# A change to a kernel

A Trainium2 kernel in Tile. Each change is traced through the code before it is run; then its result is given, and at the end why.

## The inputs

From the reference program:

~~~python
D_MODEL = 1024
BATCH = 1
SEQ = 256
DEPTH = 1
N_MIXERS = 2
EPS = 1e-6
ATT_Q_HEADS = 16
ATT_KV_HEADS = 4
ATT_GROUP = ATT_Q_HEADS // ATT_KV_HEADS
ATT_HEAD_DIM = 64
WINDOW = 128
ATT_BLOCK = 128
REL_BUCKETS = 32
REL_MAX_DIST = 128
RET_HEADS = 4
RET_QK_DIM = D_MODEL // RET_HEADS
RET_V_DIM = 2 * RET_QK_DIM
RET_CHUNK = 128
ROPE_BASE = 10000.0
FFN_HIDDEN = -(-8 * D_MODEL // (3 * 256)) * 256
DEPTH_2 = 2
GRID_W = 64
CTX_LEN = 256
LN_EPS = 1e-5
HEAD_DIM = 64
N_HEADS_A = D_MODEL // (2 * HEAD_DIM)
V_DIM = 2 * HEAD_DIM
QK_W = N_HEADS_A * 2 * HEAD_DIM
V_W = N_HEADS_A * V_DIM
ATTN_OUT = V_W
ATTN_SCALE = HEAD_DIM ** -0.5
Q_BLOCK = 128
ROPE_AXIS_PAIRS = HEAD_DIM // 4
CHUNK = 128
SGU_GROUPS = 4
SGU_W = D_MODEL // 2
SGU_GC = SGU_W // SGU_GROUPS
AB_IN = 2 * QK_W + V_W + 2 * SGU_W
AB_OUT = ATTN_OUT + SGU_W
AB_SPLITS = [QK_W, 2 * QK_W, 2 * QK_W + V_W, 2 * QK_W + V_W + SGU_W]
POOL_WINDOWS = (2, 4, 8, 16)
N_POOL_GROUPS = len(POOL_WINDOWS)
P_HEADS = 8
def setup_inputs(seed=0):
    out = dict(first_inputs(seed))
    for name, value in second_inputs(seed + 1).items():
        if name != "x":
            out[name + "_2"] = value
    return out
def setup_inputs(seed=0):
    import zlib
    import numpy as np
    out = dict(_drawn_inputs(seed))
    spreads = {}
    factors = {'att_sink': 64.0,
     'mix_norm_pre': 3.535,
     'mix_norm_post': 2.702,
     'ffn_norm_post': 3.246,
     'ada_b_2': 2.995,
     'diff_lam_2': 5.476,
     'diff_norm_g_2': 23.652,
     'sgu_ln_g_2': 22.225,
     'sgu_ln_b_2': 45.488,
     'sgu_b_2': 7.431,
     'pool_scale_2': 4.878}
    for name, (base, spread) in spreads.items():
        noise = np.random.default_rng([zlib.crc32(name.encode()), seed]).standard_normal(out[name].shape)
        drawn = base * np.exp(spread * noise) if base else spread * noise
        out[name] = __import__('jax').numpy.asarray(drawn.astype(out[name].dtype))
    for name, factor in factors.items():
        out[name] = (out[name] * factor).astype(out[name].dtype)
    return out
~~~

## The kernel

This version passes the check below. Parts that the changes do not touch are left out, as marked.

~~~python
import math
from contextlib import ExitStack
import numpy as np
import concourse.bass as bass
import concourse.tile as tile
from concourse import mybir
from concourse._compat import with_exitstack
F32 = mybir.dt.float32
F32R = mybir.dt.float32r
F16 = mybir.dt.float16
I32 = mybir.dt.int32
U32 = mybir.dt.uint32
AF = mybir.ActivationFunctionType
OP = mybir.AluOpType
AX = mybir.AxisListType.X
P = 128
D = 1024
KD = 8
NTOK = 256
FFT = 22
# ... lines 21 to 24 left out
NEG = -3.0e38
GSC = 16384.0
PAIRS = [(a, 16 // (a + 1)) for a in range(16)]
NCAND = sum(n for _, n in PAIRS)
C_MPRE, C_MPOST, C_FPRE, C_FPOST = 0, 8, 16, 24
C_AB1, C_AB2 = 32, 80
# ... lines 31 to 35 left out
@with_exitstack
def tile_two_blocks(ctx: ExitStack, tc: tile.TileContext, t: dict, taps=None):
    nc = tc.nc
# ... lines 39 to 52 stand in the diff
    p_dr = ctx.enter_context(tc.tile_pool(name="dr", bufs=1, space=bass.MemoryType.DRAM))
    def tap(name, src, view=None):
        if name in taps:
            nc.sync.dma_start(out=taps[name] if view is None else view(taps[name]), in_=src)
    def tap_acc(name, acc):
        if name in taps:
            for i in range(4):
                y = s1(512)
                nc.vector.tensor_copy(out=y, in_=acc[i])
                tap(name, y, lambda a, i=i: a[i // 2 * P:i // 2 * P + P, i % 2 * 512:i % 2 * 512 + 512])
    def mm(shape):
        n = int(np.prod(shape[1:]))
        b = ps_mm.tile([P, 512], F32, tag="mm", name="mm")
        v = b[:, 0:n]
        if len(shape) == 3:
            v = v.rearrange("p (a b) -> p a b", b=shape[2])
        return v
    def acc_tile():
        return [mm([P, 512]) for _ in range(4)]
    def t4(n=1024, dt=F32):
        b = p_t4.tile([P, 1024], F32, tag="t4", name="t4")
        if dt != F32:
            b = b.bitcast(dt)
        return b[:, 0:n]
# ... lines 77 to 81 left out
    def big(dt=F32):
        return p_big.tile([P, 4096], dt, tag="big", name="big")
    def big_T(dt, n=16):
        b = big(dt).rearrange("p (k n) -> p k n", n=NTOK)
# ... lines 86 to 92 stand in the diff
    nc.sync.dma_start(out=c_row, in_=t["c"].partition_broadcast(P))
    nc.sync.dma_start(out=cols, in_=t["cols"])
    nc.sync.dma_start(out=kst, in_=t["kst"])
# ... lines 96 to 111 left out
    def load(src, shape=None):
        r = p_raw.tile([P, 1024], F32, tag="raw", name="raw")
        v = r if shape is None else r.rearrange(shape[0], **shape[1])
        nc.sync.dma_start(out=v, in_=src)
        return r
    def split(r, lo_eng=None):
        hi = p_hi.tile([P, 1024], F32R, tag="hi", name="hi")
        lo = p_lo.tile([P, 1024], F32R, tag="lo", name="lo")
        nc.scalar.activation(out=hi, in_=r, func=AF.Copy)
        (lo_eng or nc.vector).tensor_tensor(out=lo, in0=r, in1=hi.bitcast(F32), op=OP.subtract)
        return hi, lo
    def hilo(src, hi, lo, lo_eng=None):
        nc.scalar.activation(out=hi, in_=src, func=AF.Copy)
        (lo_eng or nc.vector).tensor_tensor(out=lo, in0=src, in1=hi.bitcast(F32), op=OP.subtract)
    def mm3(out, pairs):
        n = len(pairs)
        for i, (sh, sl, mh, ml) in enumerate(pairs):
# ... lines 129 to 131 left out
    def gemm_t(out, wh, wl, hT):
        wh = wh.rearrange("p (k c) -> p k c", c=P)
        wl = wl.rearrange("p (k c) -> p k c", c=P)
        mm3(out, [(wh[:, k, :], wl[:, k, :], hT[0][:, k, :], hT[1][:, k, :]) for k in range(KD)])
    def gemm_n(acc, sT, wh, wl, first, last):
        sh, sl = sT
        for hf in range(2):
            o = acc[hf * 2:hf * 2 + 2]
            w = [slice(c * 512, c * 512 + 512) for c in range(2)]
            tk = slice(hf * P, hf * P + P)
            for c in range(2):
                nc.tensor.matmul(o[c], lhsT=sh[:, tk], rhs=wh[:, w[c]], start=first, stop=False)
            for c in range(2):
                nc.tensor.matmul(o[c], lhsT=sh[:, tk], rhs=wl[:, w[c]], start=False, stop=False)
            for c in range(2):
                nc.tensor.matmul(o[c], lhsT=sl[:, tk], rhs=wh[:, w[c]], start=False, stop=last)
    def silu_row(row):
        nc.scalar.activation(out=row, in_=row, func=AF.Silu)
        return row
    mods = [const.tile([P, 48], F32, name=f"mod{i}") for i in range(4)]
    def ada(w, row, mod, bcol, chunks):
        for j in chunks:
            r = load(w[j])
            nc.vector.scalar_tensor_tensor(out=r, in0=r, scalar=1.0, in1=row, op0=OP.mult, op1=OP.mult,
                                           accum_out=mod[:, j:j + 1])
            if j % 8 == 7:
                s = slice(j - 7, j + 1)
                nc.vector.tensor_tensor(out=mod[:, s], in0=mod[:, s], in1=cols[:, bcol + j - 7:bcol + j + 1],
                                        op=OP.add)
            yield
    pending = []
    def pump(n):
        while n > 0 and pending:
            try:
                next(pending[0])
                n -= 1
            except StopIteration:
                pending.pop(0)
    def drain():
        pump(10 ** 6)
    def row_of(col8):
        out = t4()
        for q in range(2):
            b = mm([P, 4, P])
            for i in range(4):
                nc.tensor.matmul(b[:, i, :], lhsT=col8[:, q * 4 + i:q * 4 + i + 1].to_broadcast([P, P]), rhs=ident,
                                 start=True, stop=True)
            nc.scalar.activation(out=out[:, q * 512:q * 512 + 512], in_=b.rearrange("p a b -> p (a b)"), func=AF.Copy)
        return out
    def row_dma(src):
        r = t4()
        nc.sync.dma_start(out=r, in_=src.partition_broadcast(P))
        return r
    def cmul(a, b):
        o = p_sm.tile([P, 8], F32, tag="c8", name="c8")
        nc.vector.tensor_tensor(out=o, in0=a, in1=b, op=OP.mult)
        return o
    def fold(sc, sh, g=None, b=None):
        s = p_sm.tile([P, 8], F32, tag="c8", name="c8")
        if g is None:
            nc.vector.tensor_scalar(out=s, in0=sc, scalar1=1.0, scalar2=None, op0=OP.add)
            return s, sh
        nc.vector.scalar_tensor_tensor(out=s, in0=sc, scalar=1.0, in1=g, op0=OP.add, op1=OP.mult)
        if b is None:
            return s, sh
        o = p_sm.tile([P, 8], F32, tag="c8", name="c8")
        nc.vector.scalar_tensor_tensor(out=o, in0=sc, scalar=1.0, in1=b, op0=OP.add, op1=OP.mult)
        nc.vector.tensor_tensor(out=o, in0=o, in1=sh, op=OP.add)
        return s, o
    def to_T(src, sc, sh, dst, tapname=None):
        for q in range(4):
            b = mm([P, 2, NTOK])
            for i in range(2):
                dc = q * 2 + i
                for hf in range(2):
                    nc.tensor.transpose(b[:, i, hf * P:hf * P + P], src[:, hf, dc * P:dc * P + P], ident)
            f = s1(512).rearrange("p (a b) -> p a b", b=NTOK)
            for i in range(2):
                dc = q * 2 + i
                nc.vector.tensor_scalar(out=f[:, i, :], in0=b[:, i, :], scalar1=sc[:, dc:dc + 1],
                                        scalar2=sh[:, dc:dc + 1], op0=OP.mult, op1=OP.add)
            if tapname:
                tap(tapname, f, lambda a, q=q: a[:, q * 2:q * 2 + 2, :])
            s = slice(q * 2, q * 2 + 2)
            hilo(f, dst[0][:, s, :], dst[1][:, s, :])
        return dst
# ... lines 218 to 225 stand in the diff
            nc.scalar.activation(out=s1(512), in_=chunks[i], func=AF.Square, accum_out=ss[:, i:i + 1])
        s4 = ss.rearrange("p (a b) -> p a b", b=2)
        r = sm(2)
        nc.vector.tensor_tensor(out=r, in0=s4[:, :, 0], in1=s4[:, :, 1], op=OP.add)
        rsqrt(r, r, EPS, 1.0 / D)
        return r
    def chunks_of(x):
        return [x[:, i // 2, (i % 2) * 512:(i % 2) * 512 + 512] for i in range(4)]
    def rms_nat(src, dst):
        r = rms_scale(chunks_of(src))
# ... lines 236 to 242 stand in the diff
            tmp = s1(512)
# ... lines 244 to 250 stand in the diff
                tmp = s1(512)
                nc.vector.tensor_tensor(out=tmp, in0=acc[i], in1=grow[:, (i % 2) * 512:(i % 2) * 512 + 512], op=OP.mult)
                nc.vector.scalar_tensor_tensor(out=xc[i], in0=xc[i], scalar=ALPHA, in1=tmp, op0=OP.mult, op1=OP.add)
            mv = ln_stats(X[:, hf, :])
            nc.vector.tensor_scalar(out=n_out[:, hf, :], in0=X[:, hf, :], scalar1=mv[0], scalar2=mv[1],
                                    op0=OP.subtract, op1=OP.mult)
        for hf in range(2):
            tmp = t4()
            nc.gpsimd.tensor_tensor(out=tmp, in0=n_out[:, hf, :], in1=lgrow, op=OP.mult)
            nc.gpsimd.tensor_tensor(out=X[:, hf, :], in0=tmp, in1=lbrow, op=OP.add)
    def ln_stats(src):
        n = src.shape[-1]
        k = n // 512
        st = p_sm.tile([P, 2, 6], F32, tag="st", name="st")
        for i in range(k):
            nc.vector.bn_stats(out=st[:, i, :], in_=src[:, i * 512:i * 512 + 512])
# ... lines 267 to 271 left out
    crow = silu_row(c_row)
    mod1 = mods[0]
    for _ in ada(t["ada1"], crow, mod1, C_AB1, range(0, 16)):
        pass
    rb = const.tile([32, 16], F32, name="rb")
    nc.sync.dma_start(out=rb, in_=t["rel_bias"])
    oh = t4(512)
    nc.sync.dma_start(out=oh[0:32, :], in_=t["relhot"][0:32, :])
    msk = t4(512)
    nc.sync.dma_start(out=msk[0:16, :], in_=t["relhot"][32:48, :])
    b = mm([P, 512])
    nc.tensor.matmul(b[0:16, :], lhsT=rb, rhs=oh[0:32, :], start=True, stop=True)
    nc.vector.tensor_tensor(out=msk[0:16, :], in0=b[0:16, :], in1=msk[0:16, :], op=OP.add)
    btab = p_dr.tile([16, 512], F32, name="btab")
    nc.sync.dma_start(out=btab, in_=msk[0:16, :])
    biases = [big()[:, 0:8 * 384].rearrange("p (h k) -> p h k", k=384) for _ in range(2)]
    bt = btab[:, :]
    for i in range(2):
        nc.sync.dma_start(out=biases[i], in_=bass.AP(tensor=bt.tensor, offset=bt.offset + 8 * i * 512,
# ... lines 291 to 300 stand in the diff
    kT = B2[:, 2048:2560].rearrange("p (j n) -> p j n", n=NTOK)
    vR = B2[:, 2560:3072].rearrange("p (s c) -> p s c", c=NTOK)
    kv = B2[:, 3072:4096].rearrange("p (s c) -> p s c", c=512)
    acc = [mm([P, 512]) for _ in range(2)]
    for k2 in range(4):
        wh, wl = split(load(t["att_kv"][k2]))
        for kk in range(2):
            k = k2 * 2 + kk
            w = slice(kk * 512, kk * 512 + 512)
            for hf in range(2):
                o = acc[hf]
                tk = slice(hf * P, hf * P + P)
                nc.tensor.matmul(o, lhsT=hT[0][:, k, tk], rhs=wh[:, w], start=(k == 0), stop=False)
                nc.tensor.matmul(o, lhsT=hT[0][:, k, tk], rhs=wl[:, w], start=False, stop=False)
                nc.tensor.matmul(o, lhsT=hT[1][:, k, tk], rhs=wh[:, w], start=False, stop=(k == 7))
    for hf in range(2):
        nc.scalar.activation(out=kv[:, hf, :], in_=acc[hf], func=AF.Copy)
    b = mm([P, 2, NTOK])
    for j in range(2):
        for hf in range(2):
            nc.tensor.matmul(b[:, j, (1 - hf) * P:(2 - hf) * P], lhsT=kv[:, hf, j * P:j * P + P], rhs=rev,
                             start=True, stop=True)
    nc.scalar.activation(out=kT, in_=b, func=AF.Copy)
    b = mm([P, 2, NTOK])
# ... lines 325 to 331 stand in the diff
        nc.scalar.activation(out=qT[:, j, :], in_=b, func=AF.Copy, scale=0.125)
    oTh, oTl = big_T(F32R, 8)
    pT_all = big()
    pT_buf = [pT_all[:, 512 * i:512 * i + 512].rearrange("p (s q) -> p s q", q=NTOK) for i in range(8)]
    st = {}
    def a_scores(u):
# ... lines 338 to 340 left out
        pr = slice(64 * par, 64 * par + 64)
        sk = sink[:, head:head + 1]
        b = mm([P, 2, NTOK])
        for hf in range(2):
            nc.tensor.matmul(b[:, hf, :], lhsT=qT[pr, j, hf * P:hf * P + P], rhs=kT[pr, kt, :], start=True, stop=True)
        lg = s1(512).rearrange("p (s q) -> p s q", q=NTOK)
        for hf in range(2):
# ... lines 348 to 354 left out
        for hf in range(2):
# ... lines 356 to 361 left out
        for hf in range(2):
# ... lines 363 to 365 left out
    def a_transpose(u):
        lg = st.pop(("p", u))
        b = mm([P, 2, NTOK])
# ... lines 369 to 372 left out
        nc.scalar.activation(out=pT, in_=b, func=AF.Copy)
        st["t", u] = pT
    def a_values(u):
        j, par = divmod(u, 2)
        pT = st.pop(("t", u))
        if par == 0:
            st["o", j] = mm([P, NTOK])
        o = st["o", j]
        kvh = 2 * (j // 4) + par
        for s in range(2):
            nc.tensor.matmul(o[64 * par:64 * par + 64, :], lhsT=vR[:, s, kvh * 64:kvh * 64 + 64], rhs=pT[:, s, :],
# ... lines 384 to 392 stand in the diff
            a_values(u - 3)
        pump(1)
    acc = acc_tile()
    for k in range(8):
        wh, wl = split(load(t["att_o"][k]))
        gemm_n(acc, (oTh[:, k, :], oTl[:, k, :]), wh, wl, k == 0, k == 7)
# ... lines 399 to 410 stand in the diff
    c2_row = CB[:, 2048:3072]
    cc_row = CB[:, 3072:4096]
    nc.sync.dma_start(out=c2_row, in_=t["c_2"].partition_broadcast(P))
    crow2 = silu_row(c2_row)
    nc.sync.dma_start(out=cc_row, in_=t["c_ctx"].partition_broadcast(P))
    ccrow = silu_row(cc_row)
    mod2, mod3, modc = mods[1], mods[2], mods[3]
    pending.append(ada(t["ada2"][0], crow2, mod2, C_AB2, range(0, 16)))
    pending.append(ada(t["ada2"][0], ccrow, modc, C_AB2, range(0, 16)))
    pending.append(ada(t["ada2"][0], crow2, mod2, C_AB2, range(16, 48)))
    uh, ul = big_T(F32R)[0], big_T(F32R)[0]
    uh2, ul2 = big_T(F32R, 8)
    uT = [(uh[:, j, :], ul[:, j, :]) if j < 16 else (uh2[:, j - 16, :], ul2[:, j - 16, :]) for j in range(FFT)]
    for j in range(FFT):
        b = mm([P, 2, NTOK])
        for s in range(2):
            wh, wl = split(load(t["ffn_in"][s * FFT + j]))
            gemm_t(b[:, s, :], wh, wl, hT)
        a = s1()
        nc.scalar.activation(out=a, in_=b[:, 0, :], func=AF.Silu)
# ... lines 431 to 447 stand in the diff
    to_T(cx, sc, sh, cT)
    sc, sh = fold(mod2[:, 8:16], mod2[:, 0:8])
    hT = to_T(X, sc, sh, hT_tiles(), "ab_hx")
    lamv = t4(256)
# ... lines 452 to 461 left out
    QB = big()
    qT = QB[:, 0:2048].rearrange("p (h n) -> p h n", n=NTOK)
    gv = QB[:, 2048:3072].rearrange("p (s c) -> p s c", c=512)
    gu = QB[:, 3072:4096].rearrange("p (s c) -> p s c", c=512)
    kT = big().rearrange("p (h n) -> p h n", n=512)
    vA = big().rearrange("p (s c) -> p s c", c=D)
    rpi = 0
    def rope_T(o, hf, dst):
        nonlocal rpi
        x3 = o.rearrange("p (g z f) -> p g z f", z=2, f=32)
        a, bb = x3[:, :, 0, :], x3[:, :, 1, :]
        cs = cosT[:, hf, 0:32].unsqueeze(1).to_broadcast([P, 8, 32])
        sn = sinT[:, hf, 0:32].unsqueeze(1).to_broadcast([P, 8, 32])
        r = rp[rpi % 2]
        rpi += 1
        r3 = r.rearrange("p (g z f) -> p g z f", z=2, f=32)
        tb = s1(512).rearrange("p (z g f) -> p z g f", z=2, f=32)
        nc.vector.tensor_tensor(out=tb[:, 0], in0=bb, in1=sn, op=OP.mult)
        nc.vector.tensor_tensor(out=tb[:, 1], in0=a, in1=sn, op=OP.mult)
        nc.vector.tensor_tensor(out=r3[:, :, 0, :], in0=a, in1=cs, op=OP.mult)
# ... lines 482 to 485 left out
    def nat_T(r, dst):
        bt = mm([P, 4, P])
# ... lines 488 to 502 stand in the diff
                w = slice(kk * 512, kk * 512 + 512)
                for (s, hf, o) in srcs:
                    tk = slice(hf * P, hf * P + P)
# ... lines 506 to 511 stand in the diff
                rope_T(o4[hf], hf, qT[:, q4:q4 + 4, hf * P:hf * P + P])
        elif gidx < 4:
            for hf in range(2):
                rope_T(o4[hf], hf, kT[:, q4:q4 + 4, 256 + hf * P:256 + hf * P + P])
            for hf in range(2):
                r = rp[2 + hf]
                nc.scalar.activation(out=r, in_=o4[2 + hf], func=AF.Copy)
                nat_T(r, kT[:, q4:q4 + 4, hf * P:hf * P + P])
        elif gidx < 6:
            for i in range(4):
                nc.scalar.activation(out=vA[:, (i + 2) % 4, gidx % 2 * 512:gidx % 2 * 512 + 512], in_=o4[i],
                                     func=AF.Copy)
# ... lines 524 to 536 stand in the diff
                                op1=OP.mult)
        nc.gpsimd.tensor_tensor(out=gv[:, hf, :], in0=gv[:, hf, :], in1=lg_row[:, 0:512], op=OP.mult)
        nc.gpsimd.tensor_tensor(out=gv[:, hf, :], in0=gv[:, hf, :], in1=lg_row[:, 512:1024], op=OP.add)
        b = mm([P, 4, P])
        for g in range(4):
            nc.tensor.matmul(b[:, g, :], lhsT=sws[:, g, :], rhs=gv[:, hf, g * P:g * P + P], start=True, stop=True)
        for g in range(4):
            nc.vector.scalar_tensor_tensor(out=gu[:, hf, g * P:g * P + P], in0=b[:, g, :],
                                           scalar=cols[:, C_SGUB + g:C_SGUB + g + 1],
                                           in1=gu[:, hf, g * P:g * P + P], op0=OP.add, op1=OP.mult)
    for g2 in range(2):
        b = mm([P, 2, NTOK])
        for i in range(2):
# ... lines 550 to 557 stand in the diff
        h, hf = divmod(u, 2)
        dn = sm(2)
        e2 = t4()
        e = [e2[:, 0:512], e2[:, 512:1024]]
        for m in range(2):
            b = mm([P, 512])
            pr = slice(64 * m, 64 * m + 64)
# ... lines 565 to 575 left out
    def d_transpose(u):
        p = st.pop(("p", u))
        bt = mm([P, 4, P])
        for s in range(4):
            nc.tensor.transpose(bt[:, s, :], p[:, s * P:s * P + P], ident)
        aT = rp[u % 4].rearrange("p (s q) -> p s q", q=P)
        nc.scalar.activation(out=aT, in_=bt, func=AF.Copy)
        st["t", u] = aT
    def d_values(u):
        h, hf = divmod(u, 2)
        aT = st.pop(("t", u))
        if hf == 0:
            st["o", h] = mm([P, 2, P])
# ... lines 589 to 604 left out
    def d_out(h):
        on = st.pop(("n", h))
        b = mm([P, NTOK])
        for z in range(2):
# ... lines 609 to 618 stand in the diff
            d_values(u - 3)
        if u >= 5 and u % 2 == 1 and (u - 5) // 2 < 8:
            d_out((u - 5) // 2)
# ... lines 622 to 653 stand in the diff
            g = e2 // 8
            b = mm([P, 2, NTOK])
            for i in range(2):
                wh, wl = split(load(t["u"][li, e2 * 2 + i]), lo_eng)
# ... lines 658 to 677 stand in the diff
            ti4 = tif.rearrange("p (h z) k -> p h z k", z=2)
            nc.vector.tensor_scalar(out=ti4[:, :, 0, :], in0=ti4[:, :, 0, :], scalar1=float(P), scalar2=None,
# ... lines 680 to 683 left out
            for a in range(9):
                for (dst, src, eng) in ((cs, tv4, nc.vector), (ci, ti4, nc.gpsimd)):
                    if a < 8:
                        n = PAIRS[a][1]
                        eng.tensor_tensor(out=dst[:, :, off:off + n], in0=src[:, :, 1, 0:n],
                                          in1=src[:, :, 0, a:a + 1].to_broadcast([P, 16, n]), op=OP.add)
                    else:
                        n = 8
                        eng.tensor_tensor(out=dst[:, :, off:off + n], in0=src[:, :, 0, 8:16],
# ... lines 693 to 700 stand in the diff
                nc.vector.max_index(out=bp[:, h, 0:8], in_max=bs[:, h, 0:8], in_values=s)
                nc.vector.match_replace(out=s, in_to_replace=bs[:, h, 0:8], in_values=s, imm_value=NEG)
                nc.vector.max(out=bs[:, h, 8:16], in_=s)
                nc.vector.max_index(out=bp[:, h, 8:16], in_max=bs[:, h, 8:16], in_values=s)
                if h % 2 == 1:
                    yield
            bpf = qh_flat[:, 2560:2816].rearrange("p (h k) -> p h k", k=16)
            nc.vector.tensor_copy(out=bpf, in_=bp)
            idx = qh_flat[:, 2816:3072].rearrange("p (h k) -> p h k", k=16)
            for h in range(16):
# ... lines 711 to 716 left out
                if h % 2 == 1:
                    yield
            ii = bp.rearrange("p h k -> p (h k)")
            iu = ti.rearrange("p r k -> p (r k)")
# ... lines 721 to 726 left out
            nc.vector.tensor_tensor(out=gt, in0=bs, in1=bs[:, :, 0:1].to_broadcast([P, 16, 16]), op=OP.subtract)
# ... lines 728 to 733 left out
            yield
# ... lines 735 to 752 left out
        def g_block(c, n0):
            sl = slice(n0, n0 + 8)
            def v(q):
                return pk16[:, q, sl].rearrange("p (a n) -> p a n", n=4).unsqueeze(2)
            o = t4(2048, F16)
            o2 = o[:, 0:1024].rearrange("p (a i n) -> p a i n", a=2, n=4)
            o1 = o[:, 1024:1536].rearrange("p (a i n) -> p a i n", a=2, n=4)
            oh_ = o[:, 1536:2048].rearrange("p (a i n) -> p a i n", a=2, n=4)
            nc.vector.tensor_tensor(out=o2, in0=v(1).to_broadcast([P, 2, P, 4]),
                                    in1=iota4.unsqueeze(1).to_broadcast([P, 2, P, 4]), op=OP.is_equal)
            nc.vector.tensor_tensor(out=o1, in0=v(0).to_broadcast([P, 2, 64, 4]),
                                    in1=iota4[:, c * 64:c * 64 + 64, :].unsqueeze(1).to_broadcast([P, 2, 64, 4]),
                                    op=OP.is_equal)
            nc.vector.tensor_tensor(out=oh_, in0=o1, in1=v(2).to_broadcast([P, 2, 64, 4]), op=OP.mult)
            nc.vector.tensor_tensor(out=o1, in0=o1, in1=v(3).to_broadcast([P, 2, 64, 4]), op=OP.mult)
            ol_ = o1
            b = mm([P, 8, 64])
            for n in range(8):
                a, m = divmod(n, 4)
                nc.tensor.matmul(b[:, n, :], lhsT=o2[:, a, :, m], rhs=oh_[:, a, :, m], start=True, stop=False)
                nc.tensor.matmul(b[:, n, :], lhsT=o2[:, a, :, m], rhs=ol_[:, a, :, m], start=False, stop=True)
            for gg in range(4):
                ag = grp(c * 4 + gg)[:, :, sl]
                nc.vector.scalar_tensor_tensor(out=ag, in0=b[:, :, gg * 16:gg * 16 + 16].rearrange("p n i -> p i n"),
                                               scalar=1.0 / GSC, in1=ag, op0=OP.mult, op1=OP.mult)
        acc = None
        def v_pair(e2):
            g = e2 // 8
            o = (e2 % 8) * 2
            w = grp(g)[:, o:o + 2, :]
            wh = s1(512, F32R).rearrange("p (a n) -> p a n", n=NTOK)
            wl = s1(512, F32R).rearrange("p (a n) -> p a n", n=NTOK)
            hilo(w, wh, wl)
# ... lines 786 to 838 stand in the diff
    z = PB[:, 2048:4096].rearrange("p (s d) -> p s d", s=2)
    mTh, mTl = big_T(F32R, 8)
    gTh, gTl = big_T(F32R, 8)
    acc = acc_tile()
    for k in range(8):
        wh, wl = split(load(t["pool_in"][k]))
        gemm_n(acc, (hT[0][:, k, :], hT[1][:, k, :]), wh, wl, k == 0, k == 7)
    for zc, ac in zip(chunks_of(z), acc):
        nc.scalar.activation(out=zc, in_=ac, func=AF.Copy)
    for k in range(8):
        b = mm([P, NTOK])
# ... lines 850 to 852 left out
        hilo(b, mTh[:, k, :], mTl[:, k, :])
    for q in range(2):
        wh, wl = split(load(t["pool_grp"][q]))
        wh = wh.rearrange("p (g k e) -> p g k e", k=2, e=NTOK)
        wl = wl.rearrange("p (g k e) -> p g k e", k=2, e=NTOK)
        for gg in range(2):
            g = q * 2 + gg
            for et in range(2):
                b = mm([P, NTOK])
                es = slice(et * P, et * P + P)
                mm3(b, [(wh[:, gg, k, es], wl[:, gg, k, es], mTh[:, g * 2 + k, :], mTl[:, g * 2 + k, :])
# ... lines 864 to 868 left out
                hilo(f, gTh[:, j, :], gTl[:, j, :])
    acc = acc_tile()
    for k in range(8):
# ... lines 872 to 878 stand in the diff
    n = np.abs(rel)
    nf = np.maximum(n, 1).astype(np.float32)
# ... lines 881 to 883 left out
def _shape_constants():
# ... lines 885 to 888 left out
    row = np.repeat(np.arange(4, dtype=f), 64)
    col = np.tile(np.arange(64, dtype=f), 4)
    inv = (10000.0 ** (-np.arange(16, dtype=f) / f(16))).astype(f)
    ang = np.concatenate([row[:, None] * inv, col[:, None] * inv], axis=-1).astype(f)
# ... lines 893 to 907 left out
    band = band.reshape(4, 2, P, NTOK).transpose(2, 1, 0, 3)
    iota = np.tile(np.repeat(np.arange(P), 4).astype(f), (P, 1))
    return {"iota": iota, "kst": kst, "relhot": relhot, "band": band}
def _layout(i):
    def tT(w, n):
        return w.reshape(KD, P, n, P).transpose(2, 1, 0, 3).reshape(n, P, 1024)
    def colv(v):
        return v.reshape(-1, P).T
    out = dict(_shape_constants())
    out["x"] = i["x"][0]
    out["c"], out["c_2"], out["c_ctx"] = i["c"], i["c_2"], i["c_ctx_2"][None]
    out["ctx"] = i["ctx_2"][0]
# ... lines 920 to 924 left out
    out["ada1"] = i["ada_w"][0].T.reshape(48, P, D)
    out["ada2"] = i["ada_w_2"].transpose(0, 2, 1).reshape(2, 48, P, D)
    order = [(2 * kt + par) * 4 + g for kt in range(2) for g in range(4) for par in range(2)]
    wqkv = i["att_w_qkv"][0]
    out["att_q"] = tT(wqkv[:, :1024].reshape(D, 16, 64)[:, order].reshape(D, 1024), 8)
    out["att_kv"] = wqkv[:, 1024:].reshape(4, 2, P, 512).transpose(0, 2, 1, 3).reshape(4, P, 1024)
    out["att_o"] = i["att_w_o"][0].reshape(16, 64, D)[order].reshape(8, P, D)
    out["ffn_in"] = tT(i["ffn_w_in"][0], 2 * FFT)
    out["ffn_out"] = i["ffn_w_out"][0].reshape(FFT, P, D)
    out["ab_in"] = i["ab_w_in_2"][0].reshape(4, 2, P, 8, 512).transpose(3, 0, 2, 1, 4).reshape(8, 4, P, 1024)
    out["ab_out"] = i["ab_w_out_2"][0].reshape(12, P, D)
    out["diff_lam"] = i["diff_lam_2"].reshape(1, 256)
    out["sgu_ln"] = np.concatenate([i["sgu_ln_g_2"], i["sgu_ln_b_2"]], axis=1)
    out["sgu_w"] = i["sgu_w_2"][0].transpose(2, 0, 1)
    out["ln_g"] = i["ln_g_2"].reshape(4, D)
    out["ln_b"] = i["ln_b_2"].reshape(4, D)
    out["pool_in"] = i["pool_w_in_2"][0].reshape(8, P, D)
# ... lines 942 to 948 stand in the diff
def kernel(**inputs):
    import concourse.bacc as bacc
    from concourse.bass_utils import run_bass_kernel_spmd
# ... lines 952 to 956 left out
    t["out"] = nc.dram_tensor("out_0_dram", (NTOK, D), F32, kind="ExternalOutput").ap()
# ... lines 958 to 960 left out
    return r.results[0]["out_0_dram"].reshape(1, NTOK, D)
~~~

## The check

Each version is built for the chip and then run in the instruction-level simulator with its race detector on. The run must end, and the outputs must be finite and agree with the reference within bounds. A version can fail by a data race, a semaphore race, a deadlock, NaN or inf, wrong values, a read of memory that it has not written, or a refusal by the build. The simulator fills memory that was never written with NaN and refuses most reads of bytes that still belong to an earlier tile. Tile gives a tile its slot at its first write; tiles of one tag take their slots in the order in which the code first writes them, while other ready work may be reordered; a deadlock over slots is found when the kernel is built. The race detector takes semaphore waits and drains, with what follows from them, as order. Queue order serves between TensorE's matmuls and transposes, except in the row-tile case below; on another engine it does not order a compute instruction's write after an earlier compute instruction's read, whatever the distance. It also counts as data races, when nothing orders them, two engines on one PSUM bank and 32-partition quadrant, reads included; two matmuls from different row tiles of one tiling mode into one bank and quadrant; and two Pool instructions in which different Q7 cores both read or both write the same 16 partitions, the cores being counted from each operand's start partition. A wait on an engine's compute instruction covers its earlier compute instructions. Most reads of SBUF or PSUM bytes last written under another tensor's name are refused, padding included.

## Change 1, to the kernel above

~~~diff
--- before.py
+++ after.py
@@ -39,14 +39,12 @@
     ctx.enter_context(nc.allow_non_contiguous_dma(reason="bias table and small rows"))
     taps = taps or {}
     const = ctx.enter_context(tc.tile_pool(name="const", bufs=1))
-    p_x = ctx.enter_context(tc.tile_pool(name="px", bufs=1))
-    p_nat = ctx.enter_context(tc.tile_pool(name="nat", bufs=1))
     p_t4 = ctx.enter_context(tc.tile_pool(name="t4", bufs=5))
     p_raw = ctx.enter_context(tc.tile_pool(name="raw", bufs=4))
     p_hi = ctx.enter_context(tc.tile_pool(name="hi", bufs=3))
     p_lo = ctx.enter_context(tc.tile_pool(name="lo", bufs=3))
     p_h = ctx.enter_context(tc.tile_pool(name="hT", bufs=1))
-    p_big = ctx.enter_context(tc.tile_pool(name="big", bufs=6))
+    p_big = ctx.enter_context(tc.tile_pool(name="big", bufs=7))
     p_s1 = ctx.enter_context(tc.tile_pool(name="s1", bufs=5))
     p_sm = ctx.enter_context(tc.tile_pool(name="sm", bufs=16))
     ps_mm = ctx.enter_context(tc.tile_pool(name="mm", bufs=8, space=bass.MemoryType.PSUM))
@@ -86,7 +84,9 @@
         return [b[:, i * n:(i + 1) * n, :] for i in range(16 // n)]
     cols = const.tile([P, NCOLS], F32, name="cols")
     kst = const.tile([P, NK], F32, name="kst")
-    X = p_x.tile([P, 2, D], F32, name="X")
+    xn = big().rearrange("p (z s d) -> p z s d", z=2, s=2)
+    X, N = xn[:, 0], xn[:, 1]
+    xspill = p_dr.tile([NTOK, D], F32, name="xspill")
     nc.sync.dma_start(out=X[:, 0, :], in_=t["x"][0:P, :])
     nc.sync.dma_start(out=X[:, 1, :], in_=t["x"][P:2 * P, :])
     c_row = t4()
@@ -218,8 +218,6 @@
     def hT_tiles():
         return (p_h.tile([P, KD, NTOK], F32R, tag="hTh", name="hTh"),
                 p_h.tile([P, KD, NTOK], F32R, tag="hTl", name="hTl"))
-    def nat():
-        return p_nat.tile([P, 2, D], F32, tag="nat", name="nat")
     def rms_scale(chunks):
         ss = sm(4)
         for i in range(4):
@@ -236,7 +234,7 @@
         for hf in range(2):
             nc.vector.tensor_scalar(out=dst[:, hf, :], in0=src[:, hf, :], scalar1=r[:, hf:hf + 1], scalar2=None,
                                     op0=OP.mult)
-    def rms_residual(acc, row):
+    def rms_residual(acc, row, X):
         r = rms_scale(acc)
         xc = chunks_of(X)
         for i in range(4):
@@ -244,7 +242,7 @@
             nc.vector.scalar_tensor_tensor(out=tmp, in0=acc[i], scalar=r[:, i // 2:i // 2 + 1],
                                            in1=row[:, (i % 2) * 512:(i % 2) * 512 + 512], op0=OP.mult, op1=OP.mult)
             nc.vector.tensor_tensor(out=xc[i], in0=xc[i], in1=tmp, op=OP.add)
-    def layer_norm_residual(acc, grow, lgrow, lbrow, n_out):
+    def layer_norm_residual(acc, grow, lgrow, lbrow, X, n_out):
         xc = chunks_of(X)
         for hf in range(2):
             for i in (hf * 2, hf * 2 + 1):
@@ -291,10 +289,9 @@
                                                      ap=[[1, P], [512, 8], [1, 384]]))
     sink = const.tile([P, 16], F32, name="sink")
     nc.sync.dma_start(out=sink, in_=t["sink"].partition_broadcast(P))
-    n1 = nat()
-    rms_nat(X, n1)
+    rms_nat(X, N)
     s1c, b1c = fold(mod1[:, 8:16], mod1[:, 0:8], cols[:, C_MPRE:C_MPRE + 8])
-    hT = to_T(n1, s1c, b1c, hT_tiles(), "h1")
+    hT = to_T(N, s1c, b1c, hT_tiles(), "h1")
     pending.append(ada(t["ada1"], crow, mod1, C_AB1, range(16, 48)))
     B2 = big()
     qT = B2[:, 0:2048].rearrange("p (j n) -> p j n", n=NTOK)
@@ -325,7 +322,7 @@
     for hf in range(2):
         nc.tensor.matmul(b[:, 1 - hf, :], lhsT=rev, rhs=kv[:, hf, 256:512], start=True, stop=True)
     nc.scalar.activation(out=vR, in_=b, func=AF.Copy)
-    for j in range(8):
+    def q_tile(j):
         wh, wl = split(load(t["att_q"][j]))
         b = mm([P, NTOK])
         gemm_t(b, wh, wl, hT)
@@ -384,9 +381,12 @@
                              start=(s == 0), stop=(s == 1))
         if par == 1:
             hilo(st.pop(("o", j)), oTh[:, j, :], oTl[:, j, :])
+    q_tile(0)
     for u in range(16 + 3):
         if u < 16:
             a_scores(u)
+        if u % 2 == 0 and u // 2 + 1 < 8:
+            q_tile(u // 2 + 1)
         if 0 <= u - 2 < 16:
             a_transpose(u - 2)
         if 0 <= u - 3 < 16:
@@ -399,12 +399,11 @@
         pump(1)
     drain()
     prow = row_of(cmul(mod1[:, 16:24], cols[:, C_MPOST:C_MPOST + 8]))
-    rms_residual(acc, prow)
+    rms_residual(acc, prow, X)
     tap("x1a", X, lambda a: a.rearrange("(s p) d -> p s d", p=P))
-    n1 = nat()
-    rms_nat(X, n1)
+    rms_nat(X, N)
     s2c, b2c = fold(mod1[:, 32:40], mod1[:, 24:32], cols[:, C_FPRE:C_FPRE + 8])
-    hT = to_T(n1, s2c, b2c, hT_tiles())
+    hT = to_T(N, s2c, b2c, hT_tiles())
     cT = big_T(F32R, 8)
     CB = big()
     rp = [CB[:, 512 * i:512 + 512 * i] for i in range(4)]
@@ -431,17 +430,16 @@
         u = s1()
         nc.vector.tensor_tensor(out=u, in0=a, in1=b[:, 1, :], op=OP.mult)
         hilo(u, uT[j][0], uT[j][1])
-        pump(2)
+        pump(1)
     acc = acc_tile()
     for k in range(FFT):
         wh, wl = split(load(t["ffn_out"][k]))
         gemm_n(acc, uT[k], wh, wl, k == 0, k == FFT - 1)
         pump(1)
-    drain()
     prow = row_of(cmul(mod1[:, 40:48], cols[:, C_FPOST:C_FPOST + 8]))
-    rms_residual(acc, prow)
+    rms_residual(acc, prow, X)
     tap("block1", X, lambda a: a.rearrange("(s p) d -> p s d", p=P))
-    cx = nat()
+    cx = N
     for hf in range(2):
         nc.sync.dma_start(out=cx[:, hf, :], in_=t["ctx"][hf * P:hf * P + P, :])
     sc, sh = fold(modc[:, 8:16], modc[:, 0:8])
@@ -488,15 +486,19 @@
         for i in range(4):
             nc.tensor.transpose(bt[:, i, :], r[:, i * P:i * P + P], ident)
         nc.scalar.activation(out=dst, in_=bt, func=AF.Copy)
-    pending.append(ada(t["ada2"][1], crow2, mod3, C_AB2 + 48, range(0, 48)))
-    for gidx in range(8):
+    pending.append(ada(t["ada2"][1], crow2, mod3, C_AB2 + 48, range(0, 16)))
+    def crow_next():
+        row = row_dma(t["c_2"])
+        silu_row(row)
+        yield from ada(t["ada2"][1], row, mod3, C_AB2 + 48, range(16, 48))
+    def ab_group(gidx):
         kvg = 2 <= gidx < 6
         o4 = [mm([P, 512]) for _ in range(4 if kvg else 2)]
         srcs = [(hT, 0, o4[0]), (hT, 1, o4[1])]
         if kvg:
             srcs += [(cT, 0, o4[2]), (cT, 1, o4[3])]
         for k2 in range(4):
-            pump(2)
+            pump(1)
             wh, wl = split(load(t["ab_in"][gidx, k2]))
             for kk in range(2):
                 k = k2 * 2 + kk
@@ -506,6 +508,8 @@
                     nc.tensor.matmul(o, lhsT=s[0][:, k, tk], rhs=wh[:, w], start=(k == 0), stop=False)
                     nc.tensor.matmul(o, lhsT=s[0][:, k, tk], rhs=wl[:, w], start=False, stop=False)
                     nc.tensor.matmul(o, lhsT=s[1][:, k, tk], rhs=wh[:, w], start=False, stop=(k == 7))
+            if k2 < 3:
+                yield
         q4 = gidx % 2 * 4
         if gidx < 2:
             for hf in range(2):
@@ -524,13 +528,19 @@
         else:
             for hf in range(2):
                 nc.scalar.activation(out=(gu if gidx == 6 else gv)[:, hf, :], in_=o4[hf], func=AF.Gelu_apprx_tanh)
-    drain()
-    catBl = big_T(F32R)[0]
-    catBh = big_T(F32R)[0]
+        yield
     sws = t4(512).rearrange("p (g c) -> p g c", c=P)
     nc.sync.dma_start(out=sws, in_=t["sgu_w"])
     lg_row = t4(1024)
     nc.sync.dma_start(out=lg_row, in_=t["sgu_ln"].partition_broadcast(P))
+    c1 = big_T(F32R)[0]
+    cat = {}
+    for i in range(4):
+        cat[i] = (c1[:, i, :], c1[:, 8 + i, :])
+        cat[8 + i] = (c1[:, 4 + i, :], c1[:, 12 + i, :])
+    for gidx in (6, 7, 0):
+        for _ in ab_group(gidx):
+            pass
     for hf in range(2):
         mu, rs = ln_stats(gv[:, hf, :])
         nc.vector.tensor_scalar(out=gv[:, hf, :], in0=gv[:, hf, :], scalar1=mu, scalar2=rs, op0=OP.subtract,
@@ -550,8 +560,11 @@
             g = g2 * 2 + i
             for hf in range(2):
                 nc.tensor.transpose(b[:, i, hf * P:hf * P + P], gu[:, hf, g * P:g * P + P], ident)
-        s = slice(8 + g2 * 2, 10 + g2 * 2)
-        hilo(b, catBh[:, s, :], catBl[:, s, :])
+        s = slice(4 + g2 * 2, 6 + g2 * 2)
+        hilo(b, c1[:, s, :], c1[:, 8 + s.start:8 + s.stop, :])
+    for gidx in (2, 4):
+        for _ in ab_group(gidx):
+            pass
     dng = p_sm.tile([P, 1], F32, tag="dng", name="dng", bufs=1)
     nc.vector.tensor_scalar(out=dng, in0=cols[:, C_DNG:C_DNG + 1], scalar1=1.0 - LAM_INIT, scalar2=None, op0=OP.mult)
     def d_scores(u):
@@ -609,10 +622,19 @@
             nc.tensor.transpose(b[:, z * P:z * P + P], on[:, z * P:z * P + P], ident)
         f = s1()
         nc.vector.tensor_scalar(out=f, in0=b, scalar1=dng, scalar2=None, op0=OP.mult)
-        hilo(f, catBh[:, h, :], catBl[:, h, :])
+        hilo(f, cat[h][0], cat[h][1])
+    rest = (x for gidx in (1, 3, 5) for x in ab_group(gidx))
     for u in range(16 + 6):
+        if u == 7:
+            for _ in rest:
+                pass
+            c2 = big_T(F32R)[0]
+            for i in range(4):
+                cat[4 + i] = (c2[:, i, :], c2[:, 4 + i, :])
         if u < 16:
             d_scores(u)
+        for _ in range(2):
+            next(rest, None)
         if 0 <= u - 2 < 16:
             d_transpose(u - 2)
         if 0 <= u - 3 < 16:
@@ -622,32 +644,22 @@
     acc = acc_tile()
     for k in range(12):
         wh, wl = split(load(t["ab_out"][k]))
-        gemm_n(acc, (catBh[:, k, :], catBl[:, k, :]), wh, wl, k == 0, k == 11)
+        gemm_n(acc, cat[k], wh, wl, k == 0, k == 11)
     tap_acc("ab_y", acc)
     def ln_rows(i, j):
         return row_dma(t["ln_g"][2 * i + j:2 * i + j + 1, :]), row_dma(t["ln_b"][2 * i + j:2 * i + j + 1, :])
-    def peer(li, hT):
+    def peer(li, hT, ada_next):
         A = {}
-        for g in range(4):
-            A[g] = big()
         qh = big().rearrange("p (g n) -> p g n", n=NTOK)
         scr = big()
         sc_ = scr.rearrange("p (s g k) -> p s g k", g=16, k=P)
-        keys = nat().rearrange("p s (g k) -> p (s g) k", k=P)
-        nc.sync.dma_start(out=keys, in_=t["keys"][li])
-        for j in range(16):
-            wh, wl = split(load(t["wq"][li, j]))
-            b = mm([P, NTOK])
-            gemm_t(b, wh, wl, hT)
-            nc.scalar.activation(out=qh[:, j, :], in_=b, func=AF.Copy)
-        for hf in range(2):
-            for g4 in range(4):
-                b = mm([P, 4, P])
-                for i in range(4):
-                    g = g4 * 4 + i
-                    nc.tensor.matmul(b[:, i, :], lhsT=qh[:, g, hf * P:hf * P + P], rhs=keys[:, g, :],
-                                     start=True, stop=True)
-                nc.scalar.activation(out=sc_[:, hf, g4 * 4:g4 * 4 + 4, :], in_=b, func=AF.Copy)
+        for g in range(4):
+            A[g] = big()
+        keys = []
+        for i in range(2):
+            kt_ = t4()
+            nc.sync.dma_start(out=kt_, in_=t["keys"][li][:, i * 1024:i * 1024 + 1024])
+            keys.append(kt_.rearrange("p (g k) -> p g k", k=P))
         def grp(g):
             return A[g].rearrange("p (i n) -> p i n", n=NTOK)
         def a_pair(e2, lo_eng=None):
@@ -658,20 +670,30 @@
                 gemm_t(b[:, i, :], wh, wl, hT)
             o = (e2 % 8) * 2
             nc.scalar.activation(out=grp(g)[:, o:o + 2, :], in_=b, func=AF.Gelu_apprx_tanh)
-        tops = nat().rearrange("p s d -> p (s d)")
-        tv = tops[:, 0:512].rearrange("p (r k) -> p r k", k=16)
-        ti = tops[:, 512:1024].bitcast(U32).rearrange("p (r k) -> p r k", k=16)
+        top_t = t4()
+        tv = top_t[:, 0:512].rearrange("p (r k) -> p r k", k=16)
+        ti = top_t[:, 512:1024].bitcast(U32).rearrange("p (r k) -> p r k", k=16)
+        tops = t4()
+        def q_group(g):
+            wh, wl = split(load(t["wq"][li, g]))
+            b = mm([P, NTOK])
+            gemm_t(b, wh, wl, hT)
+            nc.scalar.activation(out=qh[:, g, :], in_=b, func=AF.Copy)
+        def s_group(g):
+            b = mm([P, 2, P])
+            for hf in range(2):
+                nc.tensor.matmul(b[:, hf, :], lhsT=qh[:, g, hf * P:hf * P + P], rhs=keys[g // 8][:, g % 8, :],
+                                 start=True, stop=True)
+            nc.scalar.activation(out=sc_[:, :, g, :], in_=b, func=AF.Copy)
+            for hf in range(2):
+                s = sc_[:, hf, g, :]
+                r = hf * 16 + g
+                nc.vector.max(out=tv[:, r, 0:8], in_=s)
+                nc.vector.max_index(out=ti[:, r, 0:8], in_max=tv[:, r, 0:8], in_values=s)
+                nc.vector.match_replace(out=s, in_to_replace=tv[:, r, 0:8], in_values=s, imm_value=NEG)
+                nc.vector.max(out=tv[:, r, 8:16], in_=s)
+                nc.vector.max_index(out=ti[:, r, 8:16], in_max=tv[:, r, 8:16], in_values=s)
         def topk_steps():
-            for hf in range(2):
-                for g in range(16):
-                    s = sc_[:, hf, g, :]
-                    r = hf * 16 + g
-                    nc.vector.max(out=tv[:, r, 0:8], in_=s)
-                    nc.vector.max_index(out=ti[:, r, 0:8], in_max=tv[:, r, 0:8], in_values=s)
-                    nc.vector.match_replace(out=s, in_to_replace=tv[:, r, 0:8], in_values=s, imm_value=NEG)
-                    nc.vector.max(out=tv[:, r, 8:16], in_=s)
-                    nc.vector.max_index(out=ti[:, r, 8:16], in_max=tv[:, r, 8:16], in_values=s)
-                    yield
             tif = qh_flat[:, 0:512].rearrange("p (r k) -> p r k", k=16)
             nc.vector.tensor_copy(out=tif, in_=ti)
             tv4 = tv.rearrange("p (h z) k -> p h z k", z=2)
@@ -693,8 +715,8 @@
                                           in1=src[:, :, 1, 0:1].to_broadcast([P, 16, n]), op=OP.add)
                 off += n
             yield
-            bs = tops[:, 1024:1280].rearrange("p (h k) -> p h k", k=16)
-            bp = tops[:, 1280:1536].bitcast(U32).rearrange("p (h k) -> p h k", k=16)
+            bs = tops[:, 0:256].rearrange("p (h k) -> p h k", k=16)
+            bp = tops[:, 256:512].bitcast(U32).rearrange("p (h k) -> p h k", k=16)
             for h in range(16):
                 s = cs[:, h, :]
                 nc.vector.max(out=bs[:, h, 0:8], in_=s)
@@ -786,53 +808,71 @@
             for i in range(2):
                 vh, vl = split(load(t["v"][li, e2 * 2 + i]))
                 gemm_n(acc, (wh[:, i, :], wl[:, i, :]), vh, vl, e2 == 0 and i == 0, e2 == 63 and i == 1)
+        for g in range(17):
+            if g < 16:
+                q_group(g)
+            if g > 0:
+                s_group(g - 1)
         steps = topk_steps()
         for e2 in range(32):
-            a_pair(e2, nc.gpsimd if e2 < 18 else None)
-            for _ in range(2):
-                next(steps, None)
+            a_pair(e2)
+            next(steps, None)
         for _ in steps:
             pass
-        A[4], A[5] = big(), big()
-        for i in range(16):
+        for g in range(4, 7):
+            A[g] = big()
+        blocks = [0]
+        def g_run(c, upto):
+            while blocks[0] < upto:
+                g_block(c, blocks[0] * 8)
+                blocks[0] += 1
+        for i in range(24):
             a_pair(32 + i)
-            g_block(0, i * 16)
-            g_block(0, i * 16 + 8)
+            g_run(0, (i + 1) * 32 // 24)
         acc = acc_tile()
-        for q in range(2):
-            for i in range(8):
-                v_pair(q * 8 + i)
-            A[6 + q] = big()
-            for i in range(8):
-                a_pair(48 + q * 8 + i)
-        for i in range(16):
-            v_pair(16 + i)
-            g_block(1, i * 16)
-            g_block(1, i * 16 + 8)
+        for i in range(8):
+            v_pair(i)
+        A[7] = big()
+        for i in range(8):
+            a_pair(56 + i)
+        blocks[0] = 0
+        for i in range(24):
+            v_pair(8 + i)
+            g_run(1, (i + 1) * 32 // 24)
+        if ada_next is not None:
+            pending.append(ada_next())
         for i in range(32):
+            if i == 16:
+                xn = big().rearrange("p (z s d) -> p z s d", z=2, s=2)
+                nc.vector.tensor_copy(out=xn[:, 0, :, 0:1], in_=A[5].rearrange("p (a b) -> p a b", a=2)[:, :, 0:1])
+                nc.sync.dma_start(out=xn[:, 0], in_=xspill.rearrange("(s p) d -> p s d", p=P))
             v_pair(32 + i)
-        return acc
+            pump(1)
+        drain()
+        return acc, xn
     p_pk = ctx.enter_context(tc.tile_pool(name="pk", bufs=1))
-    def layer_tail(li, acc, mod):
+    def layer_tail(li, acc, mod, xn, ada_next=None):
+        X, n = xn[:, 0], xn[:, 1]
         g, b = ln_rows(li, 0)
         grow = row_of(mod[:, 16:24])
-        n = nat()
-        layer_norm_residual(acc, grow, g, b, n)
+        layer_norm_residual(acc, grow, g, b, X, n)
         o = li * 16
         sc, sh = fold(mod[:, 32:40], mod[:, 24:32], cols[:, C_LNG + o:C_LNG + o + 8], cols[:, C_LNB + o:C_LNB + o + 8])
         hT = to_T(n, sc, sh, hT_tiles(), f"peer_h{li}")
-        acc = peer(li, hT)
+        nc.sync.dma_start(out=xspill.rearrange("(s p) d -> p s d", p=P), in_=X)
+        acc, xn = peer(li, hT, ada_next)
         tap_acc(f"peer_f{li}", acc)
+        X, n = xn[:, 0], xn[:, 1]
         g, b = ln_rows(li, 1)
         grow = row_of(mod[:, 40:48])
-        n = nat()
-        layer_norm_residual(acc, grow, g, b, n)
-        return n
-    n = layer_tail(0, acc, mod2)
+        layer_norm_residual(acc, grow, g, b, X, n)
+        return xn
+    xn = layer_tail(0, acc, mod2, xn, crow_next)
+    X, N = xn[:, 0], xn[:, 1]
     o = C_LNG + 8
     ob_ = C_LNB + 8
     sc, sh = fold(mod3[:, 8:16], mod3[:, 0:8], cols[:, o:o + 8], cols[:, ob_:ob_ + 8])
-    hT = to_T(n, sc, sh, hT_tiles(), "pl_h")
+    hT = to_T(N, sc, sh, hT_tiles(), "pl_h")
     PB = big()
     band = PB[:, 0:2048].rearrange("p (s g n) -> p s g n", g=4, n=NTOK)
     nc.sync.dma_start(out=band, in_=t["band"])
@@ -872,7 +912,7 @@
         wh, wl = split(load(t["pool_out"][k]))
         gemm_n(acc, (gTh[:, k, :], gTl[:, k, :]), wh, wl, k == 0, k == 7)
     tap_acc("pl_y", acc)
-    layer_tail(1, acc, mod3)
+    X = layer_tail(1, acc, mod3, xn)[:, 0]
     for hf in range(2):
         nc.sync.dma_start(out=t["out"][hf * P:hf * P + P, :], in_=X[:, hf, :])
 def _t5_bucket(rel):
@@ -942,7 +982,7 @@
     out["pool_grp"] = i["pool_w_grp_2"][0].reshape(2, 2, 2, P, 256).transpose(0, 3, 1, 2, 4).reshape(2, P, 1024)
     out["pool_out"] = i["pool_w_out_2"][0].reshape(8, P, D)
     out["wq"] = np.stack([tT(w, 16) for w in i["peer_wq_2"]])
-    out["keys"] = i["peer_keys_2"].reshape(2, 16, P, P).transpose(0, 3, 1, 2)
+    out["keys"] = i["peer_keys_2"].reshape(2, 16, P, P).transpose(0, 3, 1, 2).reshape(2, P, 2048)
     out["u"] = i["peer_u_2"].reshape(2, P, P, KD, P).transpose(0, 1, 4, 3, 2).reshape(2, P, P, 1024)
     out["v"] = i["peer_v_2"].reshape(2, P, P, D)
     return {k: np.ascontiguousarray(v) for k, v in out.items()}
~~~

### Trace

1. The diff in order.
- Pools: `px` and `nat` (8192 bytes each) go, and `big` rises from 6 to 7 slots of 16384 bytes.
- `X` and `N` become halves of a big tile `xn`. DRAM tile `xspill` is new.
- `rms_residual` and `layer_norm_residual` take X as an argument.
- Attention: `q_tile(j)` is spread over the u loop.
- FFN: `pump(2)` becomes `pump(1)`, and the `drain()` after it goes.
- ab part: the mod3 ada is cut to range(0, 16), with the rest in `crow_next`. Groups become generators with `pump(1)`, their order changes, and the `drain()` goes. `c1` and `c2` replace catBh/catBl.
- peer: keys and top-k tiles move to t4, scores go per group, A[4..7] are allocated on a new schedule, and the spilled X is reloaded at i == 16.
- Tail: xn is passed on. Host `keys` is reshaped to (2, 128, 2048).

2. Space. Removed: 8192 + 8192 = 16384 bytes per partition. Added: one big slot, 4096 * 4 = 16384. The sum is unchanged.

3. Slots in block 1. xn, two biases, B2, the oT tile and pT_all make 6 of 7. In the FFN, xn, CB, uh, ul and uh2 are live, and cT follows. That fits.

4. Does `q_tile` come before its reader? `q_tile(0)` precedes `a_scores(0)`. At u=0 `q_tile(1)` runs, and u=2 reads j=1. At u=12 `q_tile(7)` runs, and u=14 reads it. Each tile precedes its use.

5. Do the modulation columns exist when read? At the FFN start `pending` is empty, because `drain()` ran after att_o. Three generators are appended: 16 + 16 + 32 = 64 steps. The FFN pumps 22 + 22 = 44 steps: mod2 0..15, modc 0..15, then mod2 16..27. The folds after it read modc[0:16] and mod2[0:16], and both are complete. Left over: 20 steps of mod2.

6. The ab part appends 16 steps of mod3, giving 36. `ab_group` pumps once per k2, so 8 groups * 4 = 32. The first 20 finish mod2, and 12 serve mod3 (j = 0..11). The d loop has no pump in its printed lines, and the old `drain()` is gone. Four steps, j = 12..15, remain pending. `layer_tail(0)` reads mod2 only, so its values are right. Lines 452-461, 482-485, 565-575 and 589-604 are left out; no pump in them is assumed.

7. Where do those four steps read? They multiply by `crow2`, which is `silu_row(c2_row)` with `c2_row = CB[:, 2048:3072]`. The generator runs next in peer, at `v_pair(32 + i)` / `pump(1)`, and then reads CB. CB's slot is therefore not released before that point. `crow_next` loads its own row in t4, but the older generator does not.

8. ab slots. xn, cT, CB, QB, kT, vA and c1 make 7. c2 is first written by `d_out(4)` at u=13. The `rest` groups are exhausted at u == 7, so cT's last reader comes before it. With c2 in place of cT the count is 7 again. CB being live does no harm here. Heads 0..3 need groups 0, 2 and 4, which run beforehand. Heads 4..7 start at u=8, after groups 1, 3 and 5.

9. peer slots. QB, kT, vA, c1 and c2 have ended. The old xn ends with the spill and its transposes, so at the start only CB remains. Written in order: qh, scr, A[0], A[1], A[2], A[3]. With CB that is 7. After `for _ in steps`, qh and scr are the only tiles of these that can end. A[0..3] are still read by `g_block(0, ...)` and `v_pair`. A[4] and A[5] take the two slots: CB + A[0..5] = 7.

10. A[6]. `for i in range(24): a_pair(32 + i)`: i=0..7 fills A[4], i=8..15 fills A[5], and i=16 gives e2=48, g=6, the first write of A[6]. It needs an eighth slot. Who could free one?
- A[0] needs `v_pair(0..7)`.
- CB needs the four ada steps. Their tile `r = load(w[j])` is a raw tile, and tag order puts it after every raw tile of earlier pairs.

11. Could reordering run `v_pair(0..7)` first? The activations of pairs 48..55 all write A[6], so each of these pairs' mm banks stays held until A[6] has its slot. By i=23 all eight banks are held by pairs 48..55. The last g_blocks at i=23 (`g_run(0, 32)`, blocks 30 and 31) and then `acc_tile()` need banks after them in mm order. `v_pair(0)` writes acc, so it cannot start. A[0] waits on v_pair, v_pair waits on banks, the banks wait on the A[6] activations, and those wait on A[0] or CB. CB's readers wait in raw order behind the V loads: `split` of v tiles fills hi and lo (3 slots), which only the blocked matmuls free. The cycle closes.

12. Remaining places. At i == 16 of the last loop the new xn is first written by a copy that reads A[5], and the DMA then overwrites the two marked columns; A[0] to A[5] have finished their v_pairs. The spill and reload share DRAM tile `xspill`, so the dependency is tracked. The host keys reshape keeps the order (g, k) with 1024 columns per half, matching `keys[g // 8][:, g % 8, :]`. t4 in peer holds keys twice, top_t and tops, which is 4 of 5. s_group writes `sc_[:, :, g, :]` from a [P, 2, P] bank, and the shapes agree.

13. Weighing. One fault was found: 76 pumps for 80 steps leave CB live into peer, where A[0..6] need all seven big slots. It does not depend on timing, and the slot search at build would meet it before any value is computed. The remaining doubt is a pump in unseen lines. The forecast is a deadlock over slots of tag `big` at the first write of A[6].

Verdict before the run: it deadlocks (chance of passing: 14 in 100).

### Result

The version deadlocked.

~~~text
DeadlockException: Deadlock detected!
Tile big_8494 (needed by I-10094, InstActivation from kernel.py::672) is waiting for a slot of tag 'big' (without tag= or offset=, a tile's tag is its name) of pool 'big' (bufs=7); all of that tag's slots are held by big_1386, big_5589, big_5590, big_5591, big_5592, big_8492, big_8493.
Tile t4_11834 (needed by I-11835, InstTensorTensor from kernel.py::783) is waiting for a slot of tag 't4' (without tag= or offset=, a tile's tag is its name) of pool 't4' (bufs=5); all of that tag's slots are held by t4_10763, t4_10789, t4_11676, t4_11742, t4_11808.
Tile mm_10768 (needed by I-10769, InstMatmult from kernel.py::794) is waiting for a slot of tag 'mm' (without tag= or offset=, a tile's tag is its name) of pool 'mm' (bufs=8); all of that tag's slots are held by mm_10033, mm_10121, mm_10235, mm_10323, mm_10411, mm_10525, mm_10613, mm_10701.
Tile hi_10883 (needed by I-10885, InstActivation from kernel.py::120) is waiting for a slot of tag 'hi' (without tag= or offset=, a tile's tag is its name) of pool 'hi' (bufs=3); all of that tag's slots are held by hi_10825, hi_10843, hi_10865.
Tile raw_10961 (needed by I-10962, InstDMACopy from kernel.py::115) is waiting for a slot of tag 'raw' (without tag= or offset=, a tile's tag is its name) of pool 'raw' (bufs=4); all of that tag's slots are held by raw_10881, raw_10903, raw_10921, raw_10943.
If the tiles on a line above must be live at the same time, raise bufs= for their tag or give some of them another tag.
  line 998, in kernel: with tile.TileContext(nc) as tc:
~~~

## Trying a fix

Steps 10 and 13: big_8494 is A[6]; big_1386 is CB, kept by four ada steps, and the other holders are A[0] to A[5]. Those steps must run before peer. Separately, group 3's rope_T at u=3 overwrites rp[0] between d_transpose(0) and d_values(0); it must finish earlier.

~~~diff
--- before.py
+++ after.py
@@ -629,4 +629,5 @@
             for _ in rest:
                 pass
+            drain()
             c2 = big_T(F32R)[0]
             for i in range(4):
@@ -634,5 +635,5 @@
         if u < 16:
             d_scores(u)
-        for _ in range(2):
+        for _ in range(4):
             next(rest, None)
         if 0 <= u - 2 < 16:
~~~

At u == 7 the drain runs j = 12 to 15, so CB ends with the d loop: A[0] to A[6] fill seven slots and A[7] takes A[0]'s after v_pair(7). With four steps per u, groups 1 and 3 end at u=0 and u=1, before d_transpose(0) at u=2; group 5 writes no rp. No tile is added. Doubt remains over left-out lines of the top-k and d_values, which the deadlock kept from running. Chance of passing: 77 in 100.

The patched version passed the check.

The pass confirms that the deadlock is gone; it was not run on a chip. The patch cures the slot fault. By the same count, a `drain()` anywhere between there and the first write of A[6], such as before the `ab_out` loop, would serve too; the steps need not all run before `peer` begins. The overwrite of `rp[0]` follows from printed lines, but the instructions of `d_values` that read `aT` stand in left-out lines and no run tested either hunk alone, so neither that fault nor the need of `range(4)` is proven. Given up: groups 1, 3 and 5 spread over u=0..5; they now end by u=2.

## Why change 1 failed

The rule is Tile's slot rule: a tile keeps its slot until its last use, and the instructions that a queued generator has yet to issue on a slice of it are such uses, however late it is pumped. Before the change, `pump(2)` in the FFN and again in the group loop, each loop followed by a `drain()`, saw to it that every queued reader of `CB` ran before `peer` asked for its big tiles.

On a chip. The build stops while the instructions are being ordered, so no program exists and nothing reaches a chip.

The trace in hindsight. The forecast before the first run was right. Steps 6, 7, 10 and 11 decided it, and they hold. The message settles the doubt of step 13: no pump in the unseen lines freed the seventh holder in time. Steps 6 and 4 rested partly on left-out lines. The first run could not show step 12's `xspill` order, since the build stopped first; the patched version ran it and passed. The trace named no second fault. Step 8 followed the groups by head and by slot, but did not ask which `rp` buffers they write while `d_transpose` and `d_values` use them.

To carry over. When a change removes a drain or lowers a pump rate, count queued steps against pumps, and for any step left over find which pooled tile it still reads and where that tag next needs every slot.
